# A change to a kernel

A Trainium2 kernel in raw Bass for eight cores. Each change is traced through the code before it is run; then its result is given, and at the end why.

## The inputs

From the reference program:

~~~python
D_MODEL = 1024
BATCH = 16
SEQ = 2048
DEPTH = 1
DEC_BATCH = 2
DEC_SEQ = 8192
HEAD_DIM = 64
N_Q_HEADS = 8
N_KV_HEADS = 2
GQA_GROUP = N_Q_HEADS // N_KV_HEADS
ATTN_WIDTH = N_Q_HEADS * HEAD_DIM
KV_WIDTH = N_KV_HEADS * HEAD_DIM
WINDOW = 128
BLOCK = 128
ROPE_THETA = 500000.0
ROT_DIM = HEAD_DIM // 4
N_FOURIER_GROUPS = 4
FOURIER_GROUP_WIDTH = 128
FOURIER_WIDTH = N_FOURIER_GROUPS * FOURIER_GROUP_WIDTH
N_BRANCHES = 2
IN_WIDTH = ATTN_WIDTH + 2 * KV_WIDTH + FOURIER_WIDTH + N_BRANCHES * D_MODEL
SPLITS = [ATTN_WIDTH, ATTN_WIDTH + KV_WIDTH, ATTN_WIDTH + 2 * KV_WIDTH,
          ATTN_WIDTH + 2 * KV_WIDTH + FOURIER_WIDTH]
D_FF = 4 * D_MODEL
N_META = 16
META_PAD = BLOCK - N_META
RMS_EPS = 1e-6
NEG_INF = -1e30
def setup_inputs(seed: int = 0) -> dict:
    key = jax.random.key(seed)
    ks = jax.random.split(key, 16)
    nrm = lambda k, shape, s: jax.random.normal(k, shape, jnp.float32) * s
    return {
        "x_prompt": nrm(ks[0], (BATCH, SEQ, D_MODEL), 1.0),
        "x_sample": nrm(ks[1], (DEC_BATCH, DEC_SEQ, D_MODEL), 1.0),
        "meta_tokens": nrm(ks[2], (N_META, D_MODEL), 1.0),
        "norm_mix_g": 1.0 + nrm(ks[3], (DEPTH, D_MODEL), 0.02),
        "w_in": nrm(ks[4], (DEPTH, D_MODEL, IN_WIDTH), D_MODEL ** -0.5),
        "b_gate": nrm(ks[5], (DEPTH, N_BRANCHES * D_MODEL), 0.1),
        "attn_sink": nrm(ks[6], (DEPTH, N_Q_HEADS), 0.5),
        "w_attn_out": nrm(ks[7], (DEPTH, ATTN_WIDTH, D_MODEL), ATTN_WIDTH ** -0.5),
        "w_fourier": nrm(ks[8], (DEPTH, FOURIER_WIDTH, D_MODEL), FOURIER_WIDTH ** -0.5),
        "w_out": nrm(ks[9], (DEPTH, D_MODEL, D_MODEL), D_MODEL ** -0.5),
        "norm_mlp_g": 1.0 + nrm(ks[10], (DEPTH, D_MODEL), 0.02),
        "w_mlp_up": nrm(ks[11], (DEPTH, D_MODEL, D_FF), D_MODEL ** -0.5),
        "w_mlp_down": nrm(ks[12], (DEPTH, D_FF, D_MODEL), D_FF ** -0.5),
        "norm_final_g": 1.0 + nrm(ks[13], (D_MODEL,), 0.02),
    }
~~~

## The kernel

This version passes the check below. Parts that the changes do not touch are left out, as marked.

~~~python
import numpy as np
import concourse.bass as bass
import concourse.mybir as mybir
from contextlib import ExitStack
from concourse.bass_utils import run_bass_kernel_spmd
F32 = mybir.dt.float32
BF16 = mybir.dt.bfloat16
AF = mybir.ActivationFunctionType
ALU = mybir.AluOpType
D = 1024
SEQ = 2048
DSEQ = 8192
NMETA = 16
LP = SEQ + NMETA
LS = DSEQ + NMETA
# ... lines 16 to 42 stand in the diff
    ang = (pos.astype(np.float32)[None, :] * inv[:, None]).astype(np.float32)
    c = np.cos(ang).astype(np.float32)
    s = np.sin(ang).astype(np.float32)
# ... lines 46 to 48 left out
def _consts(core):
    r = core % 4
    ident = np.eye(128, dtype=np.float32)
# ... lines 52 to 60 left out
    for j in range(8):
        c0 = 64 * (1 - j % 2)
        vones[:, j, c0:c0 + 64] = own[:, j:j + 1]
    pj = np.arange(128)[:, None]
    pi = np.arange(128)[None, :]
    mp = (pi <= pj).astype(np.float32)
    mn = (pj <= pi).astype(np.float32)
    masks = np.stack([mp, mn, mp * (1.0 if r > 0 else 0.0), mn * (1.0 if r < 3 else 0.0)], axis=1)
# ... lines 69 to 76 stand in the diff
    return {
# ... lines 78 to 84 stand in the diff
        self.sem = es.enter_context(nc.semaphore("s_" + name))
        self.step = step
        self.base = 0
    def after(self, i):
        return self.base + self.step * (i + 1)
    def close(self, n):
        self.base += self.step * n
class Bank:
    def __init__(self, nc, es, name, shape, dtype):
        self.tile = nc.alloc_psum_tensor(name, shape, dtype)
        self.full = es.enter_context(nc.semaphore("s_full_" + name))
        self.free = es.enter_context(nc.semaphore("s_free_" + name))
        self.uses = 0
class Psum:
    def __init__(self):
        self.book = {}
        self.turn = {}
# ... lines 102 to 109 left out
    def at(self, key):
        return self.book[key]
class Arena:
    def __init__(self, nc, base, end):
        self.nc, self.base, self.end, self.cur, self.n = nc, base, end, base, 0
    def alloc(self, shape, dtype):
        nbytes = int(np.prod(shape[1:])) * (4 if dtype == F32 else 2)
        nbytes = (nbytes + 63) // 64 * 64
        off = self.cur
        self.cur += nbytes
        assert self.cur <= self.end, ("SBUF arena overflow", self.cur, self.end)
        self.n += 1
        return self.nc.alloc_sbuf_tensor_at("sb%d_%d" % (self.base, self.n), list(shape), dtype, offset=off)
    def sub(self):
        return Arena(self.nc, self.cur, self.end)
def build_program():
    nc = bass.Bass("TRN2", target_bir_lowering=False)
    es = ExitStack()
    def din(name, shape):
        return nc.dram_tensor(name, list(shape), F32, kind="ExternalInput").ap()
    def scratch(name, shape):
        return nc.dram_tensor(name, list(shape), BF16).ap()
    xp = din("xp", [2, SEQ, D])
    xsr = din("xsr", [LS, D])
    meta = din("meta", [128, D])
# ... lines 135 to 143 left out
    w_up = din("w_up", [16, 128, 2048])
# ... lines 145 to 148 left out
    c_ident = din("c_ident", [128, 128])
    c_perm = din("c_perm", [128, 128])
    c_own = din("c_own", [128, 8])
# ... lines 152 to 169 stand in the diff
    V_scr = scratch("V_scr", [3, 18, 128, 192])
    fT_scr = scratch("fT_scr", [3, 4, 128, 4, 512])
    A = Arena(nc, SB_BASE, SB_END)
# ... lines 173 to 175 left out
    ident = A.alloc([128, 128], BF16)
# ... lines 177 to 183 left out
    W0 = A.sub()
    Wg = A.alloc([128, 8, 2048], BF16)
    Wao = A.alloc([128, 4, D], BF16)
    W1 = A.sub()
    Wout = A.alloc([128, 8, D], BF16)
    R3 = A.sub()
    Wqkv = A.alloc([128, 8, 768], BF16)
    Wu = A.alloc([128, 8, 512], BF16)
# ... lines 192 to 199 stand in the diff
    xst = [A.alloc([128, D], F32) for _ in range(4)]
    xns = [A.alloc([128, D], BF16) for _ in range(3)]
    xnTs = [A.alloc([128, 8, 128], BF16) for _ in range(3)]
    uss = [A.alloc([128, 512], BF16) for _ in range(3)]
    Vs = [A.alloc([128, 192], BF16) for _ in range(3)]
    kraws = [A.alloc([128, 128], BF16) for _ in range(2)]
    qraws = [A.alloc([128, 512], BF16) for _ in range(2)]
# ... lines 207 to 225 stand in the diff
    banks = [Bank(nc, es, "ps%d" % i, [128, 512], F32) for i in range(8)]
    RT1, RM1, RF = ("t1", banks[0:2]), ("m1", banks[2:6]), ("f1", banks[6:8])
    RALL = ("all", banks)
    RG, RAF, RO, RT2 = ("g", banks[0:4]), ("af", banks[4:8]), ("o", banks[0:4]), ("t2", banks[4:8])
    RUP4, RUP, RN, RS, RDN = ("u4", banks[0:4]), ("u", banks[0:2]), ("n", banks[2:6]), ("s", banks[6:8]), ("d", banks[0:4])
    PS = Psum()
    def sig(name, step=1):
        return Sig(nc, es, name, step)
    def slots(name, n):
        return [sig("%s%d" % (name, i), 16) for i in range(n)]
    S_cpool, S_csp, S_sink = sig("c_pool"), sig("c_sp"), sig("sink")
    S_wg, S_wao, S_wf, S_wout, S_wup, S_wdn = [sig(n) for n in ("wg", "wao", "wf", "wout", "wup", "wdn")]
# ... lines 238 to 251 stand in the diff
    S_ssq2, S_sq2, S_rs2, S_xn2 = [sig(n) for n in ("ssq2", "sq2", "rs2", "xn2")]
    S_mask, S_pv, S_rcp, S_den = [sig(n) for n in ("mask", "pv", "rcp", "den")]
    S_merge, S_sqr, S_fin, S_vw = [sig(n) for n in ("merge", "sqr", "fin", "vw")]
    def filled(e, key):
        b, u = PS.at(key)
        e.wait_ge(b.full, u + 1)
    def freed(e, key):
        b, u = PS.at(key)
        e.wait_ge(b.free, u + 1)
    def take(e, ring, key):
        b, u = PS.take(ring, key)
        if u:
            e.wait_ge(b.free, u)
        return b
# ... lines 266 to 282 stand in the diff
    has_k = [i for i, t in enumerate(tiles) if t["kvb"] is not None]
    has_ks = [i for i in has_k if tiles[i]["kvb"] != 18]
    has_q = [i for i, t in enumerate(tiles) if t["qt"] is not None]
    ui, ki, kj, qi = [{i: n for n, i in enumerate(l)} for l in (has_u, has_k, has_ks, has_q)]
    uo, n_uo = {}, [0, 0, 0]
    for i in has_u:
        for (sq, dst) in tiles[i]["uto"]:
            uo[(i, sq)] = n_uo[sq]
# ... lines 291 to 319 stand in the diff
    def stat(i, c):
        j = (i % 8) * 3 + c
        return stat_t[:, j:j + 1]
    def stored(e, slot, m):
        s_ = slot[m % len(slot)]
# ... lines 325 to 361 stand in the diff
            def transposed(i):
                n = tiles[i]["n"]
                e.wait_ge(S_xn.sem, S_xn.after(i))
                for hf in range(2):
                    b = take(e, RT1, ("T", i, hf))
                    for k in range(4):
                        kt = hf * 4 + k
                        ins = e.matmul(b.tile[:, k * 128:k * 128 + n], lhsT=xns[i % 3][0:n, kt * 128:(kt + 1) * 128],
                                       rhs=ident[0:n, 0:n], start=True, stop=True)
                    ins.then_inc(b.full, 1)
            def product_u(i):
                nu, xnT = tiles[i]["nu"], xnTs[i % 3]
                for hf in range(2):
                    freed(e, ("T", i, hf))
                if i in ui:
                    b = take(e, RM1, ("u", i))
                    for kt in range(8):
                        ins = e.matmul(b.tile[0:nu, :], lhsT=xnT[:, kt, 0:nu], rhs=Wu[:, kt, :],
                                       start=(kt == 0), stop=(kt == 7))
                    ins.then_inc(b.full, 1)
            def products_qkv(i):
# ... lines 383 to 390 left out
                if i in ki:
# ... lines 392 to 395 left out
                    for kt in range(8):
                        ins = e.matmul(b.tile[:, 128:128 + nu], lhsT=Wqkv[:, kt, 512:640], rhs=xnT[:, kt, 0:nu],
                                       start=(kt == 0), stop=(kt == 7))
                    ins.then_inc(b.full, 1)
            def permuted(i):
                nu = tiles[i]["nu"]
                if i in ki:
                    b, u = PS.at(("vk", i))
                    e.wait_ge(S_kc.sem, S_kc.after(ki[i]))
                    e.matmul(b.tile[:, 256:256 + nu], lhsT=perm[:], rhs=kraws[ki[i] % 2][:, 0:nu],
                             start=True, stop=True).then_inc(S_kp.sem, 1)
                if i in qi:
                    b = take(e, RM1, ("qp", i))
                    e.wait_ge(S_qraw.sem, S_qraw.after(qi[i]))
# ... lines 410 to 434 stand in the diff
                for g in range(4):
                    ins = e.matmul(b.tile[:, g * 128:(g + 1) * 128], lhsT=wut[:, g, kt * 128:(kt + 1) * 128],
                                   rhs=csf[:, :], start=True, stop=True)
                ins.then_inc(b.full, 1)
            e.wait_ge(S_cpool.sem, 16 * N_CPOOL)
# ... lines 440 to 461 left out
        def _(e):
            def load_x(i):
                if i >= 4:
                    e.wait_ge(S_xn.sem, S_xn.after(i - 4))
                e.dma_start(out=xst[i % 4][0:tiles[i]["n"], :], in_=tiles[i]["src"]).then_inc(S_x[i % 4].sem, 16)
            def load_tables(k):
                if k >= 2:
                    j = has_k[(k - 1) * TAB_GROUP - 1]
                    freed(e, ("vk", j))
                    freed(e, ("qp", max(q for q in has_q if q <= j)))
                for (tab, src) in ((ctL, c_rc), (stL, c_rs)):
# ... lines 473 to 504 stand in the diff
            e.dma_start(out=g1b[:], in_=g1[0:1, :].partition_broadcast(128)).then_inc(S_g1.sem, 16)
            for i in range(3):
                load_x(i)
            e.wait_ge(S_tabz.sem, S_tabz.after(0))
# ... lines 509 to 516 left out
            for i in range(N + 3):
# ... lines 518 to 525 left out
                    e.dma_start(out=xnT_scr[tiles[j]["qt"], :, :], in_=xnTs[j % 3][:].rearrange("p a b -> p (a b)")
                                ).then_inc(S_xo[qi[j] % 3].sem, 16)
# ... lines 528 to 530 left out
                    e.dma_start(out=V_scr[tiles[j]["sq"], tiles[j]["kvb"], :, :],
                                in_=Vs[kj[j] % 3][:, :]).then_inc(S_vo[kj[j] % 3].sem, 16)
                if i == ends[2] + 3:
# ... lines 534 to 540 stand in the diff
                around(F, m)
# ... lines 542 to 548 stand in the diff
                n = tiles[i]["n"]
                e.wait_ge(S_x[i % 4].sem, S_x[i % 4].after(i // 4))
# ... lines 551 to 555 left out
            def half_transposed(i):
                n = tiles[i]["n"]
                b, u = PS.at(("T", i, 0))
                e.wait_ge(b.full, u + 1)
# ... lines 560 to 567 left out
                nu = tiles[j]["nu"]
# ... lines 569 to 573 left out
                        for (sq, dst) in tiles[o]["uto"]:
                            stored(e, S_uo[sq], uo[(o, sq)])
                    e.activation(out=uss[ui[j] % 3][0:nu, :], in_=b.tile[0:nu, :], func=AF.Copy).then_inc(b.free, 1)
            def copies_qkv(j):
                nu = tiles[j]["nu"]
                if j in qi:
# ... lines 580 to 583 left out
                    e.activation(out=qraws[qi[j] % 2][:, :], in_=b.tile[:, :], func=AF.Copy).then_inc(S_qraw.sem, 1)
                if j in ki:
                    b, u = PS.at(("vk", j))
                    e.wait_ge(b.full, u + 1)
# ... lines 588 to 592 left out
                    if ki[j] >= 2:
                        e.wait_ge(S_kp.sem, S_kp.after(ki[j] - 2))
                    e.activation(out=kraws[ki[j] % 2][:, 0:nu], in_=b.tile[:, 128:128 + nu],
                                 func=AF.Copy).then_inc(S_kraw.sem, 1)
            def fourier(steps):
                for (F, m) in steps:
                    if m % 2 == 0:
# ... lines 600 to 610 stand in the diff
                    statistics(i + 2)
                if i < N:
# ... lines 613 to 624 left out
        def _(e):
# ... lines 626 to 649 left out
                n = tiles[i]["nu"]
# ... lines 651 to 675 left out
            def sines(i):
                n = tiles[i]["nu"]
                if i in ki:
# ... lines 679 to 684 left out
                    e.tensor_tensor(out=kt2[:, 0:n], in0=b.tile[:, 256:256 + n], in1=sn[:, c0:c0 + n],
                                    op=ALU.mult).then_inc(b.free, 1)
                if i in qi:
                    m = qi[i]
                    b, u = PS.at(("qp", i))
                    e.wait_ge(b.full, u + 1)
                    if m:
                        e.wait_ge(S_qrope.sem, S_qrope.after(m - 1))
                    e.tensor_tensor(out=qt2[:].rearrange("p (g q) -> p g q", g=4),
                                    in0=b.tile[:, :].rearrange("p (g q) -> p g q", g=4),
                                    in1=bass.AP(sn, c0, [[WTAB, 128], [0, 4], [1, 128]]),
                                    op=ALU.mult).then_inc(b.free, 1)
# ... lines 697 to 700 left out
            e.wait_ge(S_g1.sem, S_g1.after(0))
            e.tensor_scalar(out=g1b[:], in0=g1b[:], scalar1=float(np.sqrt(D)), scalar2=None,
# ... lines 703 to 708 stand in the diff
                if i < N:
                    half_transposed(i)
                fourier(place.get((i, 0), []))
                if i == ends[2] + 2:
                    e.wait_ge(S_csp.sem, 16 * N_CSP)
# ... lines 714 to 727 left out
        def _(e):
            def store_u(j):
                if j in ui:
# ... lines 731 to 739 stand in the diff
                if j not in kj:
                    e.tensor_tensor(out=kmP[0:64, 0:16], in0=kt1[m % 2][0:64, 0:nu], in1=kt2[0:64, 0:nu],
                                    op=ALU.add).then_inc(S_km.sem, 1)
                    e.wait_ge(S_km.sem, S_km.after(0))
                    e.tensor_tensor(out=kmP[64:128, 16:32], in0=kt1[m % 2][64:128, 0:nu],
                                    in1=kt2[64:128, 0:nu], op=ALU.add).then_inc(S_krope.sem, 1)
# ... lines 746 to 753 left out
                kc = tiles[j]["kvb"] * 128
                e.dma_start(out=kT_scr[tiles[j]["sq"], :, kc:kc + 128], in_=kTs[c % 2][:, :]).then_inc(S_ko[c % 2].sem, 16)
            def rope_q(j):
# ... lines 757 to 763 left out
                e.dma_start(out=qT_scr[tiles[j]["qt"], :, :], in_=qTs[m % 2][:, :]).then_inc(S_qo[m % 2].sem, 16)
            def fold(i):
                k = (i - 20) // 3
                if (i - 20) % 3 == 0:
                    if k:
                        e.wait_ge(S_wf.sem, k)
                    e.dma_start(out=wfa[:, :], in_=w_fa[k * 128:(k + 1) * 128, :]).then_inc(S_wfl.sem, 16)
                    e.dma_start(out=wfb[:, :], in_=w_fb[k * 128:(k + 1) * 128, :]).then_inc(S_wfl.sem, 16)
                if (i - 20) % 3 == 2:
                    e.wait_ge(S_wfl.sem, S_wfl.after(2 * k + 1))
                    e.tensor_tensor(out=Wf[:, k, :], in0=wfb[:, :], in1=wfa[:, :],
                                    op=ALU.add if k < 2 else ALU.subtract).then_inc(S_wf.sem, 1)
            def load_late(k):
                if k < 8:
# ... lines 778 to 783 stand in the diff
            for k in range(2):
# ... lines 785 to 791 stand in the diff
            e.dma_start(out=VmP[:].rearrange("p a b -> p (a b)"), in_=c_vones[:, :]).then_inc(S_cpool.sem, 16)
# ... lines 793 to 798 stand in the diff
            for i in range(N + 3):
                if 0 <= i - 1 < N:
                    store_u(i - 1)
                if i - 2 in ki:
                    rope_k(i - 2)
                if i - 2 in qi:
                    rope_q(i - 2)
# ... lines 806 to 823 stand in the diff
            for k in range(2):
                stored(e, S_ko, len(has_ks) - 1 - k)
# ... lines 826 to 1305 left out
def kernel(x_prompt, x_sample, meta_tokens, norm_mix_g, w_in, b_gate, attn_sink, w_attn_out, w_fourier, w_out,
# ... lines 1307 to 1311 left out
    f = lambda a: np.ascontiguousarray(np.asarray(a, dtype=np.float32))
    x_prompt, x_sample = f(x_prompt), f(x_sample)
# ... lines 1314 to 1325 stand in the diff
    w_ao = np.ascontiguousarray(f(w_attn_out[0]).reshape(2, 4, 64, D).transpose(1, 0, 2, 3).reshape(512, D))
    shared = {
        "meta": f(np.tile(np.asarray(meta_tokens), (8, 1))), "w_qkv": w_qkv, "w_g": f(w_in[0][:, 1280:3328]), "b_gate": f(np.asarray(b_gate[0]).reshape(16, 128).T),
# ... lines 1329 to 1337 left out
    for c in range(8):
        r, sq = c % 4, c // 4
        m = dict(shared)
        m["xp"] = np.ascontiguousarray(x_prompt[2 * c:2 * c + 2])
        whole = np.concatenate([f(meta_tokens), x_sample[sq]], axis=0)
# ... lines 1343 to 1349 left out
        r, sq = c % 4, c // 4
# ... lines 1351 to 1353 left out
~~~

## The check

Each version is built for the chip and then run in the instruction-level simulator with its race detector on. The run must end, and the outputs must be finite and agree with the reference within bounds. A version can fail by a data race, a semaphore race, a deadlock, NaN or inf, wrong values, a read of memory that it has not written, or a refusal by the build. The simulator fills memory that was never written with NaN and refuses most reads of bytes that still belong to an earlier tile.

## Change 1, to the kernel above

~~~diff
--- before.py
+++ after.py
@@ -16,27 +16,27 @@
 DFF = 4096
 EPS = 1e-6
 THETA = 500000.0
-NA_P, NB_P, NBO_P = 24, 86, 86
-NA_S, NB_S, NBO_S = 76, 108, 27
+NA_P, NB_P, NBO_P = 86, 24, 24
+NA_S, NB_S, NBO_S = 108, 76, 20
+KA_P, KA_S = NA_P // 2 + 1, NA_S // 2 + 1
 OWN = 2048
 HALO = 128
 TAB_GROUP, TAB_TILES = 6, 54
 SB_BASE = 17408
 SB_END = 229376 - 64
 def _fourier_tables(L, Na, Nb, Nbo, kstart, n0):
-    na = np.arange(Na, dtype=np.int64)[:, None]
-    ja = np.arange(Na, dtype=np.int64)[None, :]
-    m = (na * (kstart + ja)) % Na
-    ang = 2 * np.pi * m / Na
-    c, s = np.cos(ang), np.sin(ang)
-    fa = np.concatenate([c, -s, -s, -c], axis=1) / np.sqrt(Na)
-    nb = np.arange(Nb, dtype=np.int64)[:, None, None]
-    kk = kstart + np.arange(Na, dtype=np.int64)[None, :, None] + Na * np.arange(Nbo, dtype=np.int64)[None, None, :]
+    Ka = Na // 2 + 1
+    ja = np.concatenate([[0, Na // 2], np.arange(1, Na // 2, dtype=np.int64)])
+    ang = 2 * np.pi * ((np.arange(Na, dtype=np.int64)[:, None] * ja[None, :]) % Na) / Na
+    fa = np.stack([np.cos(ang), -np.sin(ang)], axis=2).reshape(Na, 2 * Ka) / np.sqrt(Na)
+    nb = np.arange(Nb, dtype=np.int64)[:, None, None, None]
+    row = np.stack([ja, Na - ja], axis=1)[None, :, :, None]
+    kk = kstart + row + Na * np.arange(Nbo, dtype=np.int64)[None, None, None, :]
     phi = 2 * np.pi * (((nb + n0) * kk) % L) / L
-    tr = np.cos(phi) / np.sqrt(Nb)
-    ti = np.sin(phi) / np.sqrt(Nb)
-    tb = np.stack([tr, ti, -tr], axis=2)
-    return fa.astype(np.float32), np.ascontiguousarray(tb.reshape(Nb, -1)).astype(np.float32)
+    c, s = np.cos(phi) / np.sqrt(Nb), np.sin(phi) / np.sqrt(Nb)
+    sg = np.array([1.0, -1.0])[None, None, :, None]
+    tb = np.stack([np.stack([c, s], axis=2), np.stack([s * sg, -c * sg], axis=2)], axis=2)
+    return fa.astype(np.float32), tb.astype(np.float32)
 def _rope_tables(pos):
     half = 8
     inv = (np.float32(THETA) ** (-np.arange(half, dtype=np.float32) / np.float32(half))).astype(np.float32)
@@ -69,8 +69,13 @@
     ch = np.arange(128)
     ang = 2 * np.pi * ((ch[:, None] * ch[None, :]) % 128) / 128
     cs = np.concatenate([np.cos(ang)[:, 0:64], np.sin(ang)[:, 1:64], np.cos(ang)[:, 64:65]], axis=1) / np.sqrt(128.0)
-    fa_p, tb_p = _fourier_tables(LP, NA_P, NB_P, NBO_P, NMETA, 0)
-    fa_s, tb_s = _fourier_tables(LS, NA_S, NB_S, NBO_S, NMETA + OWN * r, NMETA + OWN * r)
+    fa_p, tb_p = _fourier_tables(LP, NA_P, NB_P, NBO_P, 0, 0)
+    tb_p = np.ascontiguousarray(tb_p.transpose(2, 0, 1, 3, 4, 5)).reshape(2 * NB_P, -1)
+    own0 = NMETA + OWN * r
+    fa_s, tb_s = _fourier_tables(LS, NA_S, NB_S, NBO_S, own0 // NA_S * NA_S, own0)
+    tb_s = np.ascontiguousarray(tb_s).reshape(NB_S, -1)
+    msel = np.zeros((128, 4, 128), np.float32)
+    msel[:, (own0 % NA_S) // 4 - 1, :] = ident
     lead = np.arange(NMETA + OWN * r - HALO, NMETA + OWN * r + OWN + HALO)
     rc, rs = _rope_tables(np.concatenate([lead, np.arange(128), NMETA + np.arange(SEQ), NMETA + np.arange(SEQ),
                                           np.zeros(128 * (TAB_TILES - 51), np.int64)]))
@@ -78,7 +83,7 @@
         "c_ident": ident, "c_perm": perm, "c_own": own, "c_vones": np.ascontiguousarray(vones.reshape(128, 1024)),
         "c_masks": np.ascontiguousarray(masks.reshape(128, 512)).astype(np.float32),
         "c_cs": cs.astype(np.float32), "c_fa_p": fa_p, "c_tb_p": tb_p, "c_fa_s": fa_s, "c_tb_s": tb_s,
-        "c_rc": rc, "c_rs": rs,
+        "c_rc": rc, "c_rs": rs, "c_msel": msel.reshape(128, 512),
     }
 class Sig:
     def __init__(self, nc, es, name, step=1):
@@ -152,18 +157,21 @@
     c_vones = din("c_vones", [128, 1024])
     c_masks = din("c_masks", [128, 512])
     c_cs = din("c_cs", [128, 128])
-    c_fa_p = din("c_fa_p", [NA_P, 4 * NA_P])
-    c_tb_p = din("c_tb_p", [NB_P, NA_P * 3 * NBO_P])
-    c_fa_s = din("c_fa_s", [NA_S, 4 * NA_S])
-    c_tb_s = din("c_tb_s", [NB_S, NA_S * 3 * NBO_S])
+    c_fa_p = din("c_fa_p", [NA_P, 2 * KA_P])
+    c_tb_p = din("c_tb_p", [2 * NB_P, KA_P * 4 * NBO_P])
+    c_fa_s = din("c_fa_s", [NA_S, 2 * KA_S])
+    c_tb_s = din("c_tb_s", [NB_S, KA_S * 8 * NBO_S])
+    c_msel = din("c_msel", [128, 512])
     c_rc = din("c_rc", [16, TAB_TILES * 128])
     c_rs = din("c_rs", [16, TAB_TILES * 128])
     yp = nc.dram_tensor("yp", [2, SEQ, D], F32, kind="ExternalOutput").ap()
     ys = nc.dram_tensor("ys", [OWN, D], F32, kind="ExternalOutput").ap()
     wup_bf = scratch("wup_bf", [16, 128, 2048])
     wdn_bf = scratch("wdn_bf", [16, 128, 2048])
-    u_p = scratch("u_p", [2, 4, LP, 128])
-    u_s = scratch("u_s", [4, LS, 128])
+    u_p = scratch("u_p", [2, LP, 512])
+    u_s = scratch("u_s", [LS, 512])
+    y_p = scratch("y_p", [2, 2 * KA_P, NB_P, 512])
+    y_s = scratch("y_s", [2 * KA_S, NB_S, 512])
     xnT_scr = scratch("xnT_scr", [48, 128, D])
     qT_scr = scratch("qT_scr", [48, 128, 512])
     kT_scr = scratch("kT_scr", [3, 128, 18 * 128])
@@ -192,8 +200,9 @@
     g1b = A.alloc([128, D], F32)
     perm = A.alloc([128, 128], BF16)
     own = A.alloc([128, 8], F32)
-    fa_p = A.alloc([128, 4 * NA_P], BF16)
-    fa_s = A.alloc([128, 4 * NA_S], BF16)
+    fa_p = A.alloc([128, 2 * KA_P], BF16)
+    fa_s = A.alloc([128, 2 * KA_S], BF16)
+    msel = A.alloc([128, 4, 128], BF16)
     WTAB = TAB_GROUP * 128
     ctL = [A.alloc([128, WTAB], F32) for _ in range(2)]
     stL = [A.alloc([128, WTAB], F32) for _ in range(2)]
@@ -207,19 +216,23 @@
     kt1, kt2 = [A.alloc([128, 128], F32) for _ in range(2)], A.alloc([128, 128], F32)
     qt1, qt2 = [A.alloc([128, 512], F32) for _ in range(2)], A.alloc([128, 512], F32)
     kTs = [A.alloc([128, 128], BF16) for _ in range(2)]
+    KC_P, KC_S = 8, 5
+    FW = OWN + NA_S + 8
+    TB_p = A.alloc([128, KA_P, 2, 2, NBO_P], BF16)
     F0 = A.sub()
-    ug = A.alloc([128, 128, 128], BF16)
-    fT_s = A.alloc([128, LP], BF16)
-    F0 = A.sub()
-    TB_p = A.alloc([128, NA_P, 3, NBO_P], BF16)
-    TB_s = F0.alloc([128, NA_S, 3, NBO_S], BF16)
-    F0 = Arena(nc, F0.base - 32768 - 4160, F0.base - 4160 - 5120)
+    Yb_p = [A.alloc([128, KC_P, 512], BF16) for _ in range(2)]
+    frame = A.alloc([128, 4, FW], BF16)
+    fsp = A.alloc([128, FW], BF16)
+    souts = [A.alloc([128, 512], BF16) for _ in range(2)]
+    TB_s = W0.alloc([128, KA_S, 2, 2, 2, NBO_S], BF16)
+    Yb_s = [W0.alloc([128, 2 * KC_S, 512], BF16) for _ in range(2)]
+    assert W0.cur <= W1.base
+    ucs = [nc.alloc_sbuf_tensor_at("uc%d" % k, [128, 4, 512], BF16, offset=F0.base + 8192 + 4096 * k) for k in range(2)]
     wut = F0.alloc([128, 4, D], F32)
     csf = F0.alloc([128, 128], F32)
     wfa, wfb = F0.alloc([128, D], F32), F0.alloc([128, D], F32)
-    Y_s = W0.alloc([128, 128, 2 * NA_S], BF16)
-    assert W0.cur <= W1.base
-    Y_p = W1.alloc([128, 128, 2 * NA_P], BF16)
+    assert F0.cur <= A.cur
+    yas = [W1.alloc([128, 4, 512], BF16) for _ in range(3)]
     junk = W1.alloc([128, D], BF16)
     qTs = [W1.alloc([128, 512], BF16) for _ in range(2)]
     assert W1.cur <= R3.base
@@ -238,14 +251,15 @@
     S_zero, S_sexp, S_vz = [sig(n) for n in ("zero", "sexp", "vz")]
     S_wul, S_wfl = sig("wu_in", 16), sig("wf_in", 16)
     V_WG, V_WAO, V_WF, V_WOUT, V_WUP, V_WDN = 8 * 16, 4 * 16, 4, 8 * 16, 16 * 16, 16 * 16
-    N_CPOOL, N_CSP = 7, 4
+    N_CPOOL, N_CSP = 8, 4
     S_x, S_ssq, S_sq, S_rs, S_xn = slots("x_in", 4), sig("ssq"), sig("sq"), sig("rs"), sig("xn")
     S_kraw, S_qraw, S_krope, S_qrope, S_km = [sig(n) for n in ("kraw", "qraw", "krope", "qrope", "km")]
     S_uo = [slots("u%d_out" % s, 3) for s in range(3)]
     S_xo, S_vo, S_ko, S_qo = slots("xnT_out", 3), slots("v_out", 3), slots("k_out", 2), slots("q_out", 2)
-    S_tab, S_tabz, S_vset, S_tb = slots("tab", 2), sig("tabz"), sig("vset"), sig("tb", 16)
-    S_ug, S_fo, S_g1, S_g1s, S_kp = sig("ug_in", 16), sig("f_out", 16), sig("g1_in", 16), sig("g1s"), sig("kp")
-    S_kc, S_ugz = sig("kc"), sig("ugz")
+    S_tab, S_tabz, S_vset, S_tb = slots("tab", 2), sig("tabz"), sig("vset"), slots("tb", 2)
+    S_g1, S_g1s, S_kp, S_kc = sig("g1_in", 16), sig("g1s"), sig("kp"), sig("kc")
+    S_uc, S_ya, S_ybs, S_ybp = slots("uc_in", 2), slots("ya_out", 3), slots("ybs_in", 2), slots("ybp_in", 2)
+    S_fo, S_so = slots("f_out", 2), slots("so_out", 2)
     S_xh, S_yo = slots("xh_in", 4), slots("y_out", 4)
     S_xnl, S_fl, S_ql = slots("xnT_in", 2), sig("fT_in", 16), sig("qkv_in", 16)
     S_up, S_dn, S_dnu = slots("up_in", 3), slots("dn_in", 4), sig("dn_used")
@@ -266,17 +280,17 @@
     tiles = [dict(sq=2, src=xsr[LS - HALO:LS, :], n=128, nu=128, uto=[], kvb=0, qt=None)]
     for j in range(64):
         tiles.append(dict(sq=2, src=xsr[j * 128:(j + 1) * 128, :], n=128, nu=128,
-                          uto=[(2, u_s[:, j * 128:(j + 1) * 128, :])], kvb=j + 1 if j < 17 else None,
+                          uto=[(2, u_s[j * 128:(j + 1) * 128, :])], kvb=j + 1 if j < 17 else None,
                           qt=32 + j if j < 16 else None))
-    tiles.append(dict(sq=2, src=xsr[DSEQ:LS, :], n=16, nu=16, uto=[(2, u_s[:, DSEQ:LS, :])], kvb=None, qt=None))
-    tiles.append(dict(sq=0, src=meta[:, :], n=128, nu=NMETA, uto=[(s, u_p[s, :, 0:NMETA, :]) for s in range(2)], kvb=18,
+    tiles.append(dict(sq=2, src=xsr[DSEQ:LS, :], n=16, nu=16, uto=[(2, u_s[DSEQ:LS, :])], kvb=None, qt=None))
+    tiles.append(dict(sq=0, src=meta[:, :], n=128, nu=NMETA, uto=[(s, u_p[s, 0:NMETA, :]) for s in range(2)], kvb=18,
                       qt=None))
     ends = [None, None, 65]
     for s in range(2):
         for j in range(16):
             r0 = NMETA + j * 128
             tiles.append(dict(sq=s, src=xp[s, j * 128:(j + 1) * 128, :], n=128, nu=128,
-                              uto=[(s, u_p[s, :, r0:r0 + 128, :])], kvb=j, qt=s * 16 + j))
+                              uto=[(s, u_p[s, r0:r0 + 128, :])], kvb=j, qt=s * 16 + j))
         ends[s] = len(tiles) - 1
     N = len(tiles)
     has_u = [i for i, t in enumerate(tiles) if t["uto"]]
@@ -291,29 +305,38 @@
             n_uo[sq] += 1
     tab_at = {has_k[(k - 1) * TAB_GROUP - 1] + 3: k for k in range(2, (len(has_k) + TAB_GROUP - 1) // TAB_GROUP)}
     class Fourier:
-        def __init__(self, tag, sq, na, nb, nbo, fa, tb, ug, y, u_src):
-            self.tag, self.sq, self.na, self.nb, self.nbo, self.fa, self.tb = tag, sq, na, nb, nbo, fa, tb
-            self.ug, self.y, self.u_src = ug, y, u_src
-            self.a_n, self.b_n = 512 // (2 * na), 512 // nbo
-            self.parts = [(0, na)] if na < 64 else [(0, 64), (64, na)]
-            self.steps = []
-            for g in range(4):
-                for (kind, total, size) in (("A", 128, self.a_n), ("B", na, self.b_n)):
-                    for c in range(0, total, size):
-                        self.steps.append((kind, g, c, min(size, total - c), len(self.steps)))
+        def __init__(self, tag, sq, na, nb, nbo, kc, fa, tb, yb, u_src, y_scr, c0, q0):
+            self.tag, self.sq, self.na, self.nb, self.nbo, self.fa, self.tb, self.yb = tag, sq, na, nb, nbo, fa, tb, yb
+            self.u_src, self.y_scr, self.c0, self.q0 = u_src, y_scr, c0, q0
+            self.ka = na // 2 + 1
+            self.long = sq == 2
+            nq = -(-(self.ka - 2) // kc)
+            self.cuts = [0] + [2 + (self.ka - 2) * q // nq for q in range(nq + 1)]
+            self.nq, self.nc = nq + 1, nb // 4
+            self.steps = [("A", j, 0) for j in range(nb)] + [("B", q, g) for q in range(self.nq) for g in range(5)]
+            if self.long:
+                self.steps += [("C", g, t) for g in range(5) for t in range(4)]
+            self.number = {s: m for m, s in enumerate(self.steps)}
         def key(self, k):
-            kind, g, c, n, m = self.steps[k]
-            return (self.tag, kind, g, c)
-        def last(self, kind, g):
-            return max(m for (kd, gg, c, n, m) in self.steps if kd == kind and gg == g)
-    FS = Fourier("fs", 2, NA_S, NB_S, NBO_S, fa_s, TB_s, ug, Y_s, u_s)
-    FP = [Fourier("fp%d" % s, s, NA_P, NB_P, NBO_P, fa_p, TB_p, ug, Y_p, u_p[s]) for s in range(2)]
+            return (self.tag,) + self.steps[k]
+        def last(self, kind):
+            return max(m for m, s in enumerate(self.steps) if s[0] == kind)
+    FS = Fourier("fs", 2, NA_S, NB_S, NBO_S, KC_S, fa_s, TB_s, Yb_s, u_s, y_s, 0, 0)
+    FP = [Fourier("fp%d" % s, s, NA_P, NB_P, NBO_P, KC_P, fa_p, TB_p, Yb_p, u_p[s], y_p[s],
+                  NB_S // 4 + s * (NB_P // 4), s * (1 - (2 - KA_P) // KC_P)) for s in range(2)]
     order_f = [FS, FP[0], FP[1]]
     place = {}
-    for (F, i0, i1) in ((FS, ends[2] + 4, ends[0] + 4), (FP[0], ends[0] + 5, N + 2)):
+    i_m = ends[0] + 7
+    for (F, i0, i1) in ((FS, ends[2] + 4, i_m), (FP[0], i_m, N + 2)):
         where = [(i, q) for i in range(i0, i1) for q in range(4)]
-        for m in range(len(F.steps)):
-            place.setdefault(where[m * len(where) // len(F.steps)], []).append((F, m))
+        slots_f = []
+        for m, s in enumerate(F.steps):
+            if m and s[0] != F.steps[m - 1][0]:
+                slots_f += [None] * (12 if F.long else 8)
+            slots_f.append(m)
+        for k, m in enumerate(slots_f):
+            if m is not None:
+                place.setdefault(where[k * len(where) // len(slots_f)], []).append((F, m))
     in_tail = [(FP[1], m) for m in range(len(FP[1].steps))]
     def steps_at(i):
         return [x for q in range(4) for x in place.get((i, q), [])]
@@ -325,37 +348,47 @@
         e.wait_ge(s_.sem, s_.after(m // len(slot)))
     def read_by_pe(e, i):
         filled(e, ("vk" if i in ki else "u", i))
-    def evacuated(e, F, kind, g):
-        m = F.last(kind, g)
+    def evacuated(e, F, m):
         for k in (m - 1, m):
             freed(e, F.key(k))
-    def group_no(F, g):
-        return order_f.index(F) * 4 + g
-    def loads_before(F, g):
-        done = 0
-        for H in order_f:
-            for gg in range(4):
-                done += len(H.parts)
-                if H is F and gg == g:
-                    return done
     def evacuate(e, F, m, copy):
-        kind, g, c, n, _ = F.steps[m]
+        kind, j, g = F.steps[m]
         b, u = PS.at(F.key(m))
         if kind == "A":
-            if c < 2 * F.a_n:
-                if g:
-                    filled(e, F.key(F.last("B", g - 1)))
+            k = F.c0 + j // 4
+            if k >= 3:
+                stored(e, S_ya, k - 3)
+            dst, src = yas[k % 3][0:2 * F.ka, j % 4, :], b.tile[0:2 * F.ka, :]
+        elif kind == "B":
+            if j == 0 and g < 2:
+                if F is FP[0]:
+                    filled(e, FS.key(FS.last("C")))
                 elif F is FP[1]:
-                    filled(e, FP[0].key(FP[0].last("B", 3)))
-            dst = F.y[0:F.nb, c:c + n, :]
-            src = b.tile[0:F.nb, 0:n * 2 * F.na].rearrange("p (a b) -> p a b", b=2 * F.na)
+                    e.wait_ge(S_fo[0].sem, 16 * 5)
+            k0, n, rows = F.cuts[j], F.cuts[j + 1] - F.cuts[j], 128 if g < 4 else 4
+            tile_, row, at = (frame, 4 * FW, g * FW) if g < 4 else (fsp, FW, 0)
+            if j == 0:
+                dst = bass.AP(tile_, at, [[row, rows], [F.na, F.nbo], [F.na // 2, 2]])
+                src = b.tile[0:rows, 0:2 * F.nbo].rearrange("p (a b) -> p b a", b=F.nbo)
+            else:
+                f0 = k0 - 1
+                dst = bass.AP(tile_, at + f0, [[row, rows], [F.na - 2 * f0 - n + 1, 2], [F.na, F.nbo], [1, n]])
+                src = b.tile[0:rows, 0:2 * n * F.nbo].rearrange("p (h a b) -> p h b a", h=2, b=F.nbo)
         else:
-            if c < 2 * F.b_n and group_no(F, g):
-                e.wait_ge(S_fo.sem, S_fo.after(group_no(F, g) - 1))
-            dst = fT_s[:, 0:F.nbo * F.na].rearrange("p (b a) -> p b a", a=F.na)[:, :, c:c + n]
-            src = b.tile[:, 0:n * F.nbo].rearrange("p (a b) -> p b a", b=F.nbo)
+            k = F.number[("C", j, g)] - F.number[("C", 0, 0)]
+            if k >= 2:
+                stored(e, S_so, k - 2)
+            rows = 128 if j < 4 else 4
+            dst, src = souts[k % 2][0:rows, :], b.tile[0:rows, :]
         e.wait_ge(b.full, u + 1)
         copy(dst, src).then_inc(b.free, 1)
+    def folded_u(e, kt, copy):
+        b, u = PS.at(("wu", kt))
+        e.wait_ge(b.full, u + 1)
+        src = b.tile[:, :].rearrange("p (g c) -> p g c", g=4)
+        copy(Wu[:, kt, 0:256].rearrange("p (g c) -> p g c", g=4), src[:, :, 0:64])
+        copy(Wu[:, kt, 256:508].rearrange("p (g c) -> p g c", g=4), src[:, :, 64:127])
+        copy(Wu[:, kt, 508:512].rearrange("p (g c) -> p g c", g=4), src[:, :, 127:128]).then_inc(b.free, 1)
     with nc.Block() as block:
         @block.tensor
         def _(e):
@@ -410,25 +443,47 @@
                     e.matmul(b.tile[:, :], lhsT=perm[:], rhs=qraws[qi[i] % 2][:, :],
                              start=True, stop=True).then_inc(b.full, 1)
             def fourier(F, m, ring):
-                kind, g, c, n, _ = F.steps[m]
+                kind, j, g = F.steps[m]
                 b = take(e, ring, F.key(m))
-                if kind == "A" and c == 0:
-                    e.wait_ge(S_ug.sem, S_ug.after(loads_before(F, g) - 1))
-                if kind == "B" and c == 0:
-                    evacuated(e, F, "A", g)
+                if kind == "A":
+                    k = F.c0 + j // 4
+                    if j % 4 == 0:
+                        e.wait_ge(S_uc[k % 2].sem, S_uc[k % 2].after(k // 2))
+                    e.matmul(b.tile[0:2 * F.ka, :], lhsT=F.fa[0:F.na, 0:2 * F.ka], rhs=ucs[k % 2][0:F.na, j % 4, :],
+                             start=True, stop=True).then_inc(b.full, 1)
+                elif kind == "B":
+                    if j == 0 and g == 0:
+                        t_ = S_tb[0 if F.long else 1]
+                        e.wait_ge(t_.sem, t_.after(0))
+                    k = F.q0 + j
                     if g == 0:
-                        e.wait_ge(S_tb.sem, S_tb.after(0 if F is FS else 1))
-                for j in range(n):
-                    if kind == "A":
-                        turned = 2 * F.na if (g >= 2 and (c + j) % 64 == 63) else 0
-                        ins = e.matmul(b.tile[:, j * 2 * F.na:(j + 1) * 2 * F.na], lhsT=F.ug[0:F.na, :, c + j],
-                                       rhs=F.fa[0:F.na, turned:turned + 2 * F.na], start=True, stop=True)
-                    else:
-                        for cc in range(2):
-                            ins = e.matmul(b.tile[:, j * F.nbo:(j + 1) * F.nbo], lhsT=F.y[0:F.nb, :, cc * F.na + c + j],
-                                           rhs=F.tb[0:F.nb, c + j, cc + (1 if g >= 2 else 0), :],
-                                           start=(cc == 0), stop=(cc == 1))
-                ins.then_inc(b.full, 1)
+                        if F.long:
+                            e.wait_ge(S_ybs[k % 2].sem, S_ybs[k % 2].after(k // 2))
+                        else:
+                            e.wait_ge(S_ybp[k % 2].sem, S_ybp[k % 2].after(k // 2 * 2 + 1))
+                    k0, n, rows = F.cuts[j], F.cuts[j + 1] - F.cuts[j], 128 if g < 4 else 4
+                    c0, kind_ = (g * 128, g // 2) if g < 4 else (508, 0)
+                    for i in range(n):
+                        h = 1 if j == 0 else 2
+                        out = bass.AP(b.tile, i * F.nbo, [[512, rows], [(2 * n - 1 - 2 * i) * F.nbo, h], [1, F.nbo]])
+                        if F.long:
+                            for ri in range(2):
+                                ins = e.matmul(out, lhsT=F.yb[k % 2][0:F.nb, 2 * i + ri, c0:c0 + rows],
+                                               rhs=F.tb[0:F.nb, k0 + i, ri, kind_, 0:h, :], start=(ri == 0), stop=(ri == 1))
+                        else:
+                            ins = e.matmul(out, lhsT=F.yb[k % 2][0:2 * F.nb, i, c0:c0 + rows],
+                                           rhs=F.tb[0:2 * F.nb, k0 + i, kind_, 0:h, :], start=True, stop=True)
+                    ins.then_inc(b.full, 1)
+                else:
+                    if j == 0 and g == 0:
+                        evacuated(e, F, F.last("B"))
+                    rows, src, at = (128, frame, j * FW) if j < 4 else (4, fsp, 0)
+                    row = 4 * FW if j < 4 else FW
+                    for s_ in range(4):
+                        ins = e.matmul(b.tile[0:rows, :], lhsT=msel[0:rows, s_, 0:rows],
+                                       rhs=bass.AP(src, at + 4 * (s_ + 1) + g * 512, [[row, rows], [1, 512]]),
+                                       start=(s_ == 0), stop=(s_ == 3))
+                    ins.then_inc(b.full, 1)
             e.wait_ge(S_wul.sem, S_wul.after(4))
             for kt in range(8):
                 b = take(e, RALL, ("wu", kt))
@@ -473,32 +528,65 @@
                     for b0 in (0, 64):
                         e.dma_start(out=tab[k % 2][b0:b0 + 16, :], in_=src[:, k * WTAB:(k + 1) * WTAB]
                                     ).then_inc(S_tab[k % 2].sem, 16)
-            def load_u(F, g):
-                for (p0, p1) in F.parts:
-                    e.dma_start(out=F.ug[p0:p1, 0:F.nb, :].rearrange("p b c -> p (b c)"),
-                                in_=F.u_src[g, p0 * F.nb:p1 * F.nb, :].rearrange("(na nb) c -> na (nb c)", nb=F.nb)
-                                ).then_inc(S_ug.sem, 16)
+            def load_u(F, j):
+                k = F.c0 + j
+                e.dma_start(out=ucs[k % 2][0:F.na, :, :].rearrange("p b c -> p (b c)"),
+                            in_=F.u_src.rearrange("(na nb) c -> na (nb c)", nb=F.nb)[:, j * 2048:(j + 1) * 2048]
+                            ).then_inc(S_uc[k % 2].sem, 16)
+            def load_y(F, j):
+                k, k0, n = F.q0 + j, F.cuts[j], F.cuts[j + 1] - F.cuts[j]
+                if F.long:
+                    e.dma_start(out=F.yb[k % 2][0:F.nb, 0:2 * n, :],
+                                in_=F.y_scr[2 * k0:2 * (k0 + n), :, :].rearrange("m b c -> b m c")
+                                ).then_inc(S_ybs[k % 2].sem, 16)
+                else:
+                    for ri in range(2):
+                        e.dma_start(out=F.yb[k % 2][ri * F.nb:(ri + 1) * F.nb, 0:n, :],
+                                    in_=F.y_scr.rearrange("(k r) b c -> r b k c", r=2)[ri, :, k0:k0 + n, :]
+                                    ).then_inc(S_ybp[k % 2].sem, 16)
             def first_u(F):
                 for k in range(3):
                     stored(e, S_uo[F.sq], n_uo[F.sq] - 1 - k)
                 if F is FS:
                     e.wait_ge(S_wf.sem, V_WF)
-                    e.wait_ge(S_ugz.sem, 1)
                 else:
                     H = order_f[order_f.index(F) - 1]
-                    filled(e, H.key(H.last("A", 3)))
-                load_u(F, 0)
+                    filled(e, H.key(H.last("A" if H is FS else "B")))
+                for j in range(2):
+                    load_u(F, j)
             def around(F, m):
-                kind, g, c, n, _ = F.steps[m]
-                if m != F.last(kind, g):
-                    return
-                if kind == "A" and g < 3:
-                    filled(e, F.key(m))
-                    load_u(F, g + 1)
-                if kind == "B":
-                    evacuated(e, F, "B", g)
-                    e.dma_start(out=fT_scr[F.sq, :, :, g, :].rearrange("s p c -> p s c"),
-                                in_=fT_s[:, 0:OWN].rearrange("p (s c) -> p s c", s=4)).then_inc(S_fo.sem, 16)
+                kind, j, g = F.steps[m]
+                if kind == "A" and j % 4 == 3:
+                    c = j // 4
+                    if c + 2 < F.nc:
+                        filled(e, F.key(m))
+                        load_u(F, c + 2)
+                    evacuated(e, F, m)
+                    k = F.c0 + c
+                    e.dma_start(out=F.y_scr[:, 4 * c:4 * c + 4, :].rearrange("m b c -> m (b c)"),
+                                in_=yas[k % 3][0:2 * F.ka, :, :].rearrange("m b c -> m (b c)")).then_inc(S_ya[k % 3].sem, 16)
+                    if c == F.nc - 1:
+                        for d in range(3):
+                            stored(e, S_ya, k - d)
+                        for q in range(2):
+                            load_y(F, q)
+                elif kind == "B":
+                    if g == 4 and j + 2 < F.nq:
+                        filled(e, F.key(m))
+                        load_y(F, j + 2)
+                    if m == F.last("B") and not F.long:
+                        evacuated(e, F, m)
+                        for gg in range(5):
+                            r0, r1 = ((0, 128), (0, 128), (0, 128), (0, 124), (124, 128))[gg]
+                            src = frame[0:r1, gg, NMETA:LP] if gg < 4 else fsp[0:4, NMETA:LP]
+                            e.dma_start(out=fT_scr[F.sq, :, r0:r1, min(gg, 3), :].rearrange("s p c -> p s c"),
+                                        in_=src.rearrange("p (s c) -> p s c", s=4)).then_inc(S_fo[F.sq].sem, 16)
+                elif kind == "C":
+                    k = F.number[("C", j, g)] - F.number[("C", 0, 0)]
+                    freed(e, F.key(m))
+                    r0, r1 = ((0, 128), (0, 128), (0, 128), (0, 124), (124, 128))[j]
+                    e.dma_start(out=fT_scr[2, g, r0:r1, min(j, 3), :], in_=souts[k % 2][0:r1 - r0, :]
+                                ).then_inc(S_so[k % 2].sem, 16)
             e.dma_start(out=csf[:], in_=c_cs[:, :]).then_inc(S_wul.sem, 16)
             for g in range(4):
                 e.dma_start(out=wut[:, g, :], in_=w_ut[g * 128:(g + 1) * 128, :]).then_inc(S_wul.sem, 16)
@@ -534,7 +622,7 @@
                     first_u(FS)
                 for (F, m) in steps_at(i):
                     around(F, m)
-                if i == ends[0] + 4:
+                if i == i_m - 1:
                     first_u(FP[0])
             first_u(FP[1])
             for (F, m) in in_tail:
@@ -542,7 +630,10 @@
             for (slot, m) in ((S_xo, len(has_q)), (S_vo, len(has_ks))):
                 for k in range(3):
                     stored(e, slot, m - 1 - k)
-            e.wait_ge(S_fo.sem, S_fo.after(11))
+            for s_ in S_fo:
+                e.wait_ge(s_.sem, 16 * 5)
+            for k in range(2):
+                stored(e, S_so, 19 - k)
         @block.scalar
         def _(e):
             def statistics(i):
@@ -600,11 +691,8 @@
                         evacuate(e, F, m, lambda dst, src: e.activation(out=dst, in_=src, func=AF.Copy))
             statistics(0)
             statistics(1)
-            for kt in range(8):
-                b, u = PS.at(("wu", kt))
-                e.wait_ge(b.full, u + 1)
-                e.activation(out=Wu[:, kt, :].rearrange("p (t g c) -> p t g c", t=2, g=4),
-                             in_=b.tile[:, :].rearrange("p (g t c) -> p t g c", t=2, g=4), func=AF.Copy).then_inc(b.free, 1)
+            for kt in range(0, 8, 2):
+                folded_u(e, kt, lambda dst, src: e.activation(out=dst, in_=src, func=AF.Copy))
             e.wait_ge(S_vset.sem, S_vset.after(0))
             for i in range(N + 2):
                 if i + 2 < N:
@@ -703,6 +791,8 @@
                             op0=ALU.mult).then_inc(S_g1s.sem, 1)
             e.wait_ge(S_g1s.sem, 1)
             normalized(0)
+            for kt in range(1, 8, 2):
+                folded_u(e, kt, lambda dst, src: e.tensor_copy(out=dst, in_=src))
             for i in range(N + 2):
                 if i + 1 < N:
                     normalized(i + 1)
@@ -731,9 +821,7 @@
                     nu = tiles[j]["nu"]
                     freed(e, ("u", j))
                     for (sq, dst) in tiles[j]["uto"]:
-                        e.dma_start(out=dst.rearrange("a n c -> n a c"),
-                                    in_=uss[ui[j] % 3][0:nu, :].rearrange("p (a c) -> p a c", a=4)
-                                    ).then_inc(S_uo[sq][uo[(j, sq)] % 3].sem, 16)
+                        e.dma_start(out=dst, in_=uss[ui[j] % 3][0:nu, :]).then_inc(S_uo[sq][uo[(j, sq)] % 3].sem, 16)
             def rope_k(j):
                 m, nu = ki[j], tiles[j]["nu"]
                 freed(e, ("vk", j))
@@ -778,6 +866,9 @@
                     e.dma_start(out=Wg[:, k, :], in_=w_g[k * 128:(k + 1) * 128, :]).then_inc(S_wg.sem, 16)
                 elif k < 12:
                     e.dma_start(out=Wao[:, k - 8, :], in_=w_ao[(k - 8) * 128:(k - 7) * 128, :]).then_inc(S_wao.sem, 16)
+            def cast_up(k):
+                e.dma_start(out=wup_bf[k, :, :].rearrange("p (a b) -> p a b", b=1024),
+                            in_=w_up[k, :, :].rearrange("p (a b) -> p a b", b=1024)).then_inc(S_wup.sem, 16)
             e.dma_start(out=ident[:], in_=c_ident[:, :]).then_inc(S_cpool.sem, 16)
             e.dma_start(out=Wqkv[:].rearrange("p a b -> p (a b)"), in_=w_qkv[:, :]).then_inc(S_cpool.sem, 16)
             e.dma_start(out=perm[:], in_=c_perm[:, :]).then_inc(S_cpool.sem, 16)
@@ -785,7 +876,6 @@
                 e.memset(ctL[k][:], 1.0)
                 ins = e.memset(stL[k][:], 0.0)
             ins.then_inc(S_tabz.sem, 1)
-            e.memset(ug[:, NB_S:128, :], 0.0).then_inc(S_ugz.sem, 1)
             for k in range(3):
                 ins = e.memset(Vs[k][:, :], 1.0)
             ins.then_inc(S_vset.sem, 1)
@@ -793,6 +883,7 @@
             e.dma_start(out=masks[:].rearrange("p a b -> p (a b)"), in_=c_masks[:, :]).then_inc(S_cpool.sem, 16)
             e.dma_start(out=fa_p[0:NA_P, :], in_=c_fa_p[:, :]).then_inc(S_cpool.sem, 16)
             e.dma_start(out=fa_s[0:NA_S, :], in_=c_fa_s[:, :]).then_inc(S_cpool.sem, 16)
+            e.dma_start(out=msel[:].rearrange("p a b -> p (a b)"), in_=c_msel[:, :]).then_inc(S_cpool.sem, 16)
             e.memset(sinkb[:], 0.0).then_inc(S_zero.sem, 1)
             e.memset(kmP[:], 0.0).then_inc(S_vz.sem, 1)
             late = 0
@@ -806,18 +897,20 @@
                 if 20 <= i < 32:
                     fold(i)
                 if i == 40:
-                    e.dma_start(out=TB_s[0:NB_S].rearrange("p a b c -> p (a b c)"), in_=c_tb_s[:, :]).then_inc(S_tb.sem, 16)
-                if i >= ends[0] + 5 and late < 13:
+                    e.dma_start(out=TB_s[0:NB_S].rearrange("p a b c d e -> p (a b c d e)"), in_=c_tb_s[:, :]
+                                ).then_inc(S_tb[0].sem, 16)
+                if i == 44:
+                    e.dma_start(out=TB_p[0:2 * NB_P].rearrange("p a b c d -> p (a b c d)"), in_=c_tb_p[:, :]
+                                ).then_inc(S_tb[1].sem, 16)
+                if 8 <= i < 56 and i % 3 == 2:
+                    cast_up((i - 8) // 3)
+                if i >= i_m and late < 12:
                     if late == 0:
-                        filled(e, FS.key(FS.last("B", 3)))
-                        e.dma_start(out=TB_p[0:NB_P].rearrange("p a b c -> p (a b c)"), in_=c_tb_p[:, :]).then_inc(S_tb.sem, 16)
-                    else:
-                        load_late(late - 1)
-                    late += 1
-            assert late == 13
-            for k in range(16):
-                e.dma_start(out=wup_bf[k, :, :].rearrange("p (a b) -> p a b", b=1024),
-                            in_=w_up[k, :, :].rearrange("p (a b) -> p a b", b=1024)).then_inc(S_wup.sem, 16)
+                        filled(e, FS.key(FS.last("B")))
+                    for _ in range(2):
+                        load_late(late)
+                        late += 1
+            assert late == 12
             for sq in range(3):
                 for k in range(3):
                     stored(e, S_uo[sq], n_uo[sq] - 1 - k)
@@ -1314,12 +1407,12 @@
     wf = f(w_fourier[0])
     wfa, wfb = np.zeros((512, D), np.float32), np.zeros((512, D), np.float32)
     for g in range(4):
-        a0, b0, c0 = g * 64, 256 + g * 64, g * 128
+        a0, b0, c0 = g * 64, 256 + g * 63, g * 128
         wfa[a0:a0 + 64] = wf[c0:c0 + 64]
         wfb[a0 + 1:a0 + 64] = wf[c0 + 127:c0 + 64:-1]
         wfa[b0:b0 + 63] = wf[c0 + 1:c0 + 64]
         wfb[b0:b0 + 63] = wf[c0 + 127:c0 + 64:-1]
-        wfb[b0 + 63] = wf[c0 + 64]
+        wfb[508 + g] = wf[c0 + 64]
     wi = f(w_in[0])
     w_qkv = np.concatenate([wi[:, 0:512].reshape(D, 2, 4, 64).transpose(0, 2, 1, 3).reshape(D, 512), wi[:, 512:768]], axis=1)
     w_qkv = np.ascontiguousarray(w_qkv.reshape(8, 128, 768).transpose(1, 0, 2).reshape(128, 6144))
~~~

### Trace

1. Hunks in order.
- Fourier split becomes 86x24 (prompt) and 108x76 (sample). Only KA = 44 and 55 rows are transformed; mirrors come from conjugates. `_fourier_tables` is rewritten and `msel` added.
- DRAM: `u_p`, `u_s` are token-major, and `y_p`, `y_s` are new.
- SBUF: `fa_*`, `msel`, `TB_p`, `Yb_p`, `frame`, `fsp`, `souts`, `TB_s`/`Yb_s` in W0, `ucs` laid over F0, `yas` in W1.
- Semaphores: `S_ug`, `S_ugz` go; `S_uc`, `S_ya`, `S_ybs`, `S_ybp`, `S_so` come; `S_tb`, `S_fo` become lists; `N_CPOOL` = 8.
- `Fourier`, `place`, `evacuate`, `fourier`, `load_u`, `load_y`, `around` are rewritten. `folded_u` is split over ACT and DVE. TB loads, `cast_up` and `load_late` move. `wfa`/`wfb` rows are reordered.

2. Space. Old tail: 32768+4160+12416 = 49344 B. New: TB_p 8448, Yb_p 16384, frame 17344, fsp 4352, souts 2048 = 48576 B. msel adds 1024 and fa shrinks 832 to 448. Net is -128 B, so the arena that fitted still fits. W0: TB_s 17600 + Yb_s 20480 = 38080, against 40960. W1: 12288+2048+2048 = 16384, exactly Wout's size, so `W1.cur <= R3.base` holds. F0: 16384+512+8192 = 25088, below A.cur.

3. Do the tables give the right values? 86*24 = 2064 and 108*76 = 8208, both exact. With n = NB*na+nb, the phase splits into na*k/Na and (nb+n0)*k/L, and `kstart` is a multiple of Na, so k mod Na is the row. The pair (cos, -sin) gives yr, yi. Kind 0 is yr*c+yi*s and kind 1 is yr*s-yi*c; the mirror row flips yi, which `sg` does. The removed tables had the same kind-1 sign, and `fold` subtracts for k >= 2. Shapes: tb_s is (76, 55*2*2*2*20), matching `KA_S * 8 * NBO_S`; tb_p transposed is (48, 44*4*24), matching. Signs and shapes agree.

4. Channel order. `folded_u` puts cosines in 0:256, sines in 256:508 (4*63), and channel 64 in 508:512. `b0 = 256 + g * 63` and `wfb[508 + g]` use the same rows; wfa is zero there, so subtraction keeps +wf. In B, group 3 computes rows 124..127 with the wrong kind, but g == 4 recomputes columns 508..511 with kind 0 into `fsp`. The store takes `(0, 124)` from frame and `(124, 128)` from fsp. Settled.

5. B placement. Prompt cuts are 0,2,9,...,44: 7 chunks, n = 7, 2*7*24 = 336 columns. Sample: 12 chunks, n of 4 or 5, at most 200 columns. Is the mirror order right? The h=1 block lands at i+(2n-1-2i) = 2n-1-i, reversed. The destination's second start is f0+(na-2f0-n+1) = na-(f0+n-1), ascending; for f0=1, n=7, na=86 it is 79, the mirror of 7. Chunk 0 writes b*na and b*na+na/2. All columns 0..2063 (prompt) and 0..2159 (sample) are written. FW is 2164.

6. C. own0 mod 108 is 16, 12, 8, 4 for r = 0..3, so the msel index is 3, 2, 1, 0 and the offset `4 * (s_ + 1)` matches. The last read ends at column 2064, inside 2160. The unselected shifts multiply finite data by zero, so no NaN enters. The matmuls have K = 128 or 4, one bank, start on the first.

7. PSUM bits. The sample's B group does ri 0 with start then ri 1, finishing each column set before the next start. The Trainium skill's PSUM page says the first-matmul flag clears bits over the whole bank but not data; finished columns survive. Every column that `evacuate` reads has been written.

8. ucs lies over Yb_p[1]: can they collide? FP[0] loads ucs k=19,20 after FS's last A is filled, with Yb_p unused. Its `load_y` follows `evacuated(e, F, m)` for the last A, so all A reads are done. FP[1]'s `first_u` waits `filled(e, H.key(H.last(... "B")))`, after FP[0]'s last Yb_p read. FP[1] has q0 = 7, and its `load_y` again follows its own A. wut under ucs was read by the `wu` matmuls long before u was stored.

9. Semaphore counts. ucs: k=19 uses slot 1, after(9) = 160, and slot 1 has had k=1..17, nine loads, then this one. Reload c+2 follows `filled` of chunk c, so one load per slot is in flight. `S_ybp` carries two DMAs per use: k=7 is slot 1, after(7) = 128 = 4 uses x 32. The DMA page warns about sharing a semaphore; here both shares belong to one use and the full sum is awaited. `S_ya`: evacuation of chunk k waits `stored(e, S_ya, k - 3)`, and `load_y` waits the last store of each of three slots, so y is in DRAM before being read.

10. Does waiting on two frees cover four evacuations? Visible code sends even m to ACT; consecutive steps alternate, so m-1 and m are the last on each engine, and the PSUM page calls both queues strict FIFO. The DVE tail lines for FP[1] are left out.

11. frame reuse. FP[0]'s B(0,0) and B(0,1), m = 24 and 25, one per engine, both wait FS's last C. FP[1]'s wait `S_fo[0].sem, 16 * 5`, and exactly five DMAs increment it. C waits `evacuated(e, F, F.last("B"))`, m = 134, 135. souts waits `stored(e, S_so, k - 2)`. wfa/wfb under frame are finished before `first_u(FS)` by `S_wf, V_WF`.

12. Deadlock? ends[2]=65, ends[0]=82, i_m=89, N=99. FS has 156 steps + 24 gaps = 180 over 80 places, ending at (88,3); sync issues their `around` before `first_u(FP[0])` at i=88. PE's A(8) needs `load_u(2)`, issued after A(3) fills; B(2,0) needs a load issued after B(0,4), six steps earlier. Sync's visible waits in that trip concern older tiles (`load_tables` uses j = i-3), and the bank ring of two ties PE to evacuation more tightly. Sync's trip lines 509-530 are partly left out. `late` takes 2 per trip, 89..94, reaching 12. `cast_up` runs i=8..53, k=0..15.

13. W0: Wg and Wao loads wait `filled(e, FS.key(FS.last("B")))`, the last read of TB_s and Yb_s; C does not touch W0. TB_s loads at i=40, TB_p at 44 outside F0, each with its own semaphore awaited at B(0,0).

14. `folded_u` on two engines: ACT takes even kt, DVE odd, in different banks of eight, each freeing its own bank. Does PE wait for all eight before reading Wu? The lines after `S_cpool` are left out; a wait on kt=7 alone would have sufficed when ACT did all, and would not now. The printed lines do not show it. DVE's own wait is met because PE starts the wu products from `S_wul` alone. N_CPOOL 7+1 matches the one added msel load.

15. Weighing. No printed line yields a fault. The riskiest access is `load_y` into Yb_p[1] over ucs, closed by `evacuated(e, F, m)` and by the last-B wait in `first_u`. Residual risk is the unseen Wu wait (a race) and unseen sync waits (a hang). The forecast is a pass.

Verdict before the run: it passes the check (chance of passing: 80 in 100).

### Result

The version passed the check. It also gave the right result on a Trainium2 chip.

## Why change 1 passed

A near version failed with a data race:

~~~text
RaceCondition: Single-core race (core 0)
WRITE(sb17408_56_98) without proper synchronization with prior op WRITE(sb17408_56_98) that updates s_ybp_in0 to 112, but this WRITE only waited on s_ybp_in0 >= 96. Both are SDMA packets (numbered per (queue, engine) ring, over the whole run, in the order their producers registered them): prior is packets on HWDGE queue of SP (qSPDynamicHW) engines 0,1,2,3,4,5,6,7,8,9,10,11 (#338 on engine 0); current is packets on HWDGE queue of SP (qSPDynamicHW) engines 0,1,2,3,4,5,6,7,8,9,10,11 (#360 on engine 0): same ring (engine 0), but no packet from #338 up to (not including) #360 carries DMB or WB, an [cut]
[cut]
~~~

From that version to this one:

~~~diff
--- before.py
+++ after.py
@@ -314,5 +314,5 @@
             self.cuts = [0] + [2 + (self.ka - 2) * q // nq for q in range(nq + 1)]
             self.nq, self.nc = nq + 1, nb // 4
-            self.steps = [("A", j, 0) for j in range(nb)] + [("B", q, g) for q in range(nq) for g in range(5)]
+            self.steps = [("A", j, 0) for j in range(nb)] + [("B", q, g) for q in range(self.nq) for g in range(5)]
             if self.long:
                 self.steps += [("C", g, t) for g in range(5) for t in range(4)]
@@ -897,8 +897,4 @@
                 if 20 <= i < 32:
                     fold(i)
-                if i == 36:
-                    e.wait_ge(S_wf.sem, V_WF)
-                    e.memset(frame[:], 0.0)
-                    e.memset(fsp[:], 0.0)
                 if i == 40:
                     e.dma_start(out=TB_s[0:NB_S].rearrange("p a b c d e -> p (a b c d e)"), in_=c_tb_s[:, :]
~~~

The place where this could most easily break is the step list. `self.cuts` holds a first chunk plus `nq` more, so `self.nq` is `nq + 1`: 7 for a prompt (local `nq` 6) and 12 for the sample (local 11). `for q in range(self.nq) for g in range(5)` gives every loaded chunk its matmuls.

The near version used `range(nq)`, while `j + 2 < F.nq` still loaded the last chunk. For FP[0] that is k = 6, slot 0. Its two DMAs take `s_ybp_in0` from 96 to 112 and then to 128. The last wait on that slot was k = 4's, `after(5)` = 96. FP[1] has `q0` = 7, so its k = 8 load writes slot 0 again with only 96 observed. This matches the message: prior write to 112, wait at 96. The message names no loop trip, but the counts fix the pair: only k = 6's first DMA raises slot 0 to 112, its second writes other partitions, and loads after k = 8 come behind a wait for 160.

In this version B(6,0) waits for 128, and FP[1]'s `first_u` waits for B(6,4) through `filled(e, H.key(H.last(...)))`, so the order holds. The Trainium skill's DMA page states the deciding rule: two DMAs on the same queue are not ordered, and a dependent one must follow the first's full semaphore count.

The trace in hindsight. The forecast was right. 

Steps 5, 8 and 9 decided it: seven prompt chunks, the last-B wait before FP[1] reuses the buffers, and two DMAs of 16 per use awaited as one full sum. The numbers in steps 11 and 12 (134 and 135 as the last two B steps, 156 in all) imply 60 sample B steps, which fits `self.nq` = 12. No step set the step list's range beside the load condition in so many words.

Left-out lines remained in step 10 (the DVE tail), step 12 (sync's trip) and step 14 (the wait before Wu is read). The pass settles all three for the simulator. The chip run shows a right result there.

To carry over. When one count drives the loads and another drives the steps that consume them, check that both run over the same chunks: a load that no one waits for can leave its buffer unordered against the next write.
